# A change to a kernel

A Trainium2 kernel in Tile. Each change is traced through the code before it is run; then its result is given, and at the end why.

## The inputs

From the reference program:

~~~python
D_MODEL = 1024
BATCH = 1
SEQ = 256
DEPTH = 2
CHUNK = 64
HEAD_DIM = 64
EPS = 1e-6
ATTN_HEADS = 8
ATTN_WIDTH = ATTN_HEADS * HEAD_DIM
LEFT_CHUNKS = 8
BAND_CHUNKS = LEFT_CHUNKS + 1
BAND_LEN = BAND_CHUNKS * CHUNK
MAX_REL = 128
REL_TABLE = MAX_REL + CHUNK
SSM_WIDTH = D_MODEL // 4
SSM_GROUP = 16
SSM_GROUPS = SSM_WIDTH // SSM_GROUP
SSM_STATE = 64
DT_MIN = 1e-3
DT_MAX = 1e-1
RET_HEADS = 4
RET_WIDTH = RET_HEADS * HEAD_DIM
ROPE_BASE = 10000.0
MIX_WIDTH = ATTN_WIDTH + SSM_WIDTH + RET_WIDTH
IN_WIDTH = 3 * ATTN_WIDTH + SSM_WIDTH + 4 * RET_WIDTH
N_GROUPS = 4
EXPERTS_PER_GROUP = 8
N_EXPERTS = N_GROUPS * EXPERTS_PER_GROUP
TOP_K = 2
EXPERT_FF = 256
kernel_name = "hybrid_streaming_encoder_hmoe"
~~~

The reference program's inputs, by name, type and shape:

~~~text
x: float32 [1, 256, 1024]
c: float32 [1, 1024]
norm1_g: float32 [2, 1024]
norm2_g: float32 [2, 1024]
w_ada: float32 [2, 1024, 6144]
b_ada: float32 [2, 6144]
w_in: float32 [2, 1024, 2816]
attn_rel_bias: float32 [2, 8, 192]
ssm_a_re: float32 [2, 16, 64]
ssm_a_im: float32 [2, 16, 64]
ssm_log_dt: float32 [2, 16]
ssm_b_re: float32 [2, 16, 64, 16]
ssm_b_im: float32 [2, 16, 64, 16]
ssm_c_re: float32 [2, 16, 16, 64]
ssm_c_im: float32 [2, 16, 16, 64]
ssm_d: float32 [2, 256]
ssm_w_glu: float32 [2, 256, 256]
ssm_b_glu: float32 [2, 256]
ret_gn_g: float32 [2, 256]
w_out: float32 [2, 1024, 1024]
moe_w_group: float32 [2, 1024, 4]
moe_b_group: float32 [2, 4]
moe_w_expert: float32 [2, 1024, 32]
moe_b_expert: float32 [2, 32]
moe_w_gate: float32 [2, 32, 1024, 256]
moe_w_up: float32 [2, 32, 1024, 256]
moe_w_down: float32 [2, 32, 256, 1024]
final_g: float32 [1024]
~~~

## The kernel

This version passes the check below. Parts that the changes do not touch are left out, as marked.

~~~python
import collections
import contextlib
import numpy as np
import concourse.bacc as bacc
import concourse.bass as bass
import concourse.tile as tile
from concourse import mybir
from concourse.bass_utils import run_bass_kernel_spmd
F32 = mybir.dt.float32
F32R = mybir.dt.float32r
BF16 = mybir.dt.bfloat16
I32 = mybir.dt.int32
AF = mybir.ActivationFunctionType
ALU = mybir.AluOpType
AX = mybir.AxisListType
L = 2
S = 256
D = 1024
NE = 32
CAP = 64
EPS = 1e-6
# ... lines 22 to 27 stand in the diff
        out[n] = (o, o + w)
        o += w
# ... lines 30 to 39 stand in the diff
    with tc.tile_pool(name="cp", bufs=1) as cp, tc.tile_pool(name="ring", bufs=NW) as ring, \
            tc.tile_pool(name="pp", bufs=2, space=bass.MemoryType.PSUM) as pp:
        cnt = [0]
        def nm(s):
            cnt[0] += 1
# ... lines 45 to 51 stand in the diff
        @contextlib.contextmanager
        def phase(name):
            with tc.tile_pool(name=nm(name), bufs=1, reuse_waits="tile") as a, \
                    tc.tile_pool(name=nm(name), bufs=1, reuse_waits="tile") as b:
                now[:] = name, a, b
                yield
        def sb(shape, tag, dt=F32):
            name, a, b = now
            return (a if tag in FIRST[name] else b).tile(shape, dt, name=nm(tag), tag=tag, bufs=BUFS[name].get(tag, 1))
        def tagged(tag):
            return lambda shape, dt=F32: sb(shape, tag, dt)
        b4, b2, y2, b1_ = (tagged(t) for t in ("b4", "b2", "y2", "b1"))
        def big(dt=F32):
            return sb([128, 2048], "big", dt)
        def early(dt=F32):
            return sb([128, 2048], "early", dt)
        def ps(tag):
            return pp.tile([128, 512], F32, name=nm(tag), tag=tag, bufs=2)
        def wload(src, t=None):
            if t is None:
                t = ring.tile([128, 2048], F32, name=nm("w"), tag="w")
            SP.dma_start(t, src)
            return t
        def dump(name, ap):
            if dbg is not None and name in dbg:
                SP.dma_start(O[name], ap)
        def load_ada(l, g):
            return [wload(I["w_ada"][l, k * 128:(k + 1) * 128, g * 2048:(g + 1) * 2048]) for k in range(8)]
        def load_ada_slot(l, g, k, t=None):
            return wload(I["w_ada"][l, k * 128:(k + 1) * 128, g * 2048:(g + 1) * 2048], t)
        ahead = {}
        def load_win(l, i):
            return ahead.pop((l, i), None) or wload(I["win"][l, i])
        def load_wout(l, j):
            t = ring.tile([128, 2048], F32, name=nm("w"), tag="w")
            SP.dma_start(t.rearrange("p (k n) -> p k n", k=2),
                         I["w_out"][l, j * 256:(j + 1) * 256].rearrange("(k p) n -> p k n", p=128))
# ... lines 89 to 106 stand in the diff
        ada0 = load_ada(0, 0)
        x = cp.tile([128, 2, 1024], F32, name="x")
        A.dma_start(x, I["x"].rearrange("o (t p) d -> p (o t) d", p=128))
        par, prb = {}, {}
        def load_par(l, eng):
            par[l] = sb([128, NPAR], "par")
            eng.dma_start(par[l], I["par"][l])
        def load_prb(l, eng):
            prb[l] = cp.tile([128, NPRB], F32, name=f"prb{l}", tag="prb")
            eng.dma_start(prb[l], I["prb"][l])
        load_prb(0, A)
        def C(n):
            return cst[:, CST[n][0]:CST[n][1]]
        def Pm(l, n):
            if n in PRB:
                return prb[l][:, PRB[n][0]:PRB[n][1]]
            if n in PAR:
                return par[l][:, PAR[n][0]:PAR[n][1]]
            w = (CST[n][1] - CST[n][0]) // L
            return cst[:, CST[n][0] + l * w:CST[n][0] + (l + 1) * w]
        ident = C("ident")
# ... lines 128 to 132 left out
        V.tensor_copy(tri_bf, C("tri"))
        th = cp.tile([128, 8], F32, name="cth")
        A.activation(th, C("c"), AF.Tanh, scale=0.5)
        c1 = cp.tile([128, 8], F32, name="cc1")
        V.scalar_tensor_tensor(c1, th, 1.0, C("c"), op0=ALU.add, op1=ALU.mult)
        V.tensor_scalar(c1, c1, 0.5, None, op0=ALU.mult)
        modT = [cp.tile([128, 48], F32, name=f"modT{l}") for l in range(L)]
        def ada_mm(acc, k, w):
            for t in range(4):
                PE.matmul(acc[32 * t:32 * t + 32, :], c1[:, k:k + 1].to_broadcast([128, 32]), w[:, t * 512:(t + 1) * 512],
                          start=(k == 0), stop=(k == 7), tile_position=(0, 32 * t))
        def ada(l, g, wt):
            acc = ps("ac")
# ... lines 146 to 149 left out
        def ada_slot(l, j):
            g, k = 1 + j // 8, j % 8
            if k == 0:
                ada_acc[l, g] = ps("ac")
            acc = ada_acc[l, g]
            w = ahead.pop((l, "ada", j), None) or load_ada_slot(l, g, k)
# ... lines 156 to 158 left out
        def ada_row(acc):
            row = y2([128, 512])
            A.activation(row, acc, AF.Copy)
            return row
        def ada_finish(l, g, row):
            tp = ps("tr")
            for f in range(4):
                PE.transpose(tp[:, f * 128:(f + 1) * 128], row[:, f * 128:(f + 1) * 128], ident)
            V.tensor_tensor(modT[l][:, g * 16:(g + 1) * 16].rearrange("p (t f) -> p t f", t=4),
                            tp.rearrange("p (f t r) -> p t f r", f=4, t=4)[:, :, :, 0],
                            Pm(l, "bada")[:, g * 16:(g + 1) * 16].rearrange("p (t f) -> p t f", t=4), op=ALU.add)
        def mod(l, i):
            return modT[l][:, i * 8:(i + 1) * 8]
        def gate_row(l, i, dst, h):
            p = ps("tr")
            for f in range(4):
                col = modT[l][:, i * 8 + h * 4 + f:i * 8 + h * 4 + f + 1]
                PE.matmul(p[:, f * 128:(f + 1) * 128], col.to_broadcast([128, 128]), ident, start=True, stop=True)
            A.activation(dst[:, h * 512:(h + 1) * 512], p, AF.Copy)
        def rsqrt(v, w, tag):
            y = sb([128, w], tag + "y")
            G.tensor_tensor(y, v, mhalf[:, :w], op=ALU.pow)
            t = sb([128, w], tag + "t")
            V.tensor_tensor(t, y, y, op=ALU.mult)
# ... lines 183 to 199 stand in the diff
            MAGIC = 12582912.0
            V.tensor_scalar(dst, src, scale, MAGIC, op0=ALU.mult, op1=ALU.add)
            V.tensor_scalar(dst, dst, -MAGIC, None, op0=ALU.add)
        LN2H, LN2L = 0.693359375, -2.12194440e-4
        COEF = [1.0 / 5040, 1.0 / 720, 1.0 / 120, 1.0 / 24, 1.0 / 6, 0.5, 1.0]
        def expm1(src, w, tag):
            xx = sb([128, w], tag + "x")
            V.tensor_scalar(xx, src, -87.3, 88.0, op0=ALU.max, op1=ALU.min)
# ... lines 208 to 233 left out
        C2 = float(np.float32(TWO_PI - 6.28125).view(np.uint32) & np.uint32(0xFFFFF000))
        C2 = float(np.uint32(np.float32(TWO_PI - 6.28125).view(np.uint32) & np.uint32(0xFFFFF000)).view(np.float32))
        C3 = float(np.float32(TWO_PI - C1 - C2))
        PI = 3.1415925
        def mod2pi(dst, src, n):
            round_(n, src, 1.0 / TWO_PI)
            V.scalar_tensor_tensor(dst, n, -C1, src, op0=ALU.mult, op1=ALU.add)
            V.scalar_tensor_tensor(dst, n, -C2, dst, op0=ALU.mult, op1=ALU.add)
            V.scalar_tensor_tensor(dst, n, -C3, dst, op0=ALU.mult, op1=ALU.add)
            V.tensor_scalar(dst, dst, PI, -PI, op0=ALU.min, op1=ALU.max)
        def sincos(sn, cs, ang, half, neg=False):
            A.activation(sn, ang, AF.Sin, scale=(-1.0 if neg else 1.0))
            A.activation(half, ang, AF.Sin, scale=0.5)
# ... lines 247 to 255 left out
        def s5_prep():
            ldt = C("ldt")
            _, dt = expm1(ldt, 16, "e1")
            live = sb([128, 16], "live")
# ... lines 260 to 262 left out
            V.tensor_tensor(zr, C("are"), dt, op=ALU.mult)
# ... lines 264 to 271 left out
            cs = sb([128, 16], "pcs")
# ... lines 273 to 279 left out
            m2 = sb([128, 16], "m2")
            t = sb([128, 16], "m2t")
            V.tensor_tensor(m2, C("are"), C("are"), op=ALU.mult)
# ... lines 283 to 286 left out
            V.tensor_tensor(t, nr, C("are"), op=ALU.mult)
# ... lines 288 to 290 left out
            V.tensor_tensor(t, ni, C("are"), op=ALU.mult)
# ... lines 292 to 297 left out
            t16 = C("t16")[:, None, :].to_broadcast([128, 16, 16])
# ... lines 299 to 305 left out
        def s5_layer_prep(l):
# ... lines 307 to 311 left out
            for q in range(2):
                b1 = b1_([128, 8, 32])
                b2 = b1_([128, 8, 32])
# ... lines 315 to 318 left out
                p = ps("tr")
# ... lines 320 to 329 left out
        def s5(l, prep, uT, yT):
            E_, z_, end = {}, {}, {}
            def tables(st):
# ... lines 333 to 339 left out
                gs = crs_s[:, q, :].unsqueeze(2).to_broadcast([128, 16, 16])
# ... lines 341 to 348 left out
            def inner(st0):
                bus = [ps("sc").rearrange("p (h s) -> p h s", h=2) for _ in range(2)]
                for c in range(2):
                    for i, bu in enumerate(bus):
                        o, h = 32 * ((st0 + i) % 4), st0 // 4
                        PE.matmul(bu[:, c], prep[0][c][o:o + 32, h, :], uT[o:o + 32, h, :], start=True, stop=True,
                                  tile_position=(o, 0))
                for i, bu in enumerate(bus):
                    scan(st0 + i, bu)
            def scan(st, bu):
                q = l * 8 + st
                E = E_.pop(st)
                m1 = b2([128, 2, 256])
                m2 = b2([128, 2, 256])
# ... lines 363 to 375 left out
            def outer(st):
# ... lines 377 to 380 left out
                dst = end["y"][o:o + 32, st // 4, :]
# ... lines 382 to 414 left out
        def attention(l, qT, kT, v, bias, yT):
            bv = bias.rearrange("p (h k) -> p h k", h=8)
            s_, p_, o_ = {}, {}, {}
            def scores(hp):
                scs = [ps("sc") for _ in range(2)]
                for a, b, q0, k1 in ((0, 256, 128, 256), (256, 384, 0, 128)):
                    for j, sc in enumerate(scs):
                        o = slice(64 * j, 64 * j + 64)
                        PE.matmul(sc[:, a:b], qT[o, hp, q0:q0 + 128], kT[o, hp, 0:k1], start=True, stop=True,
                                  tile_position=(64 * j, 0))
# ... lines 425 to 439 left out
            def turn(h):
                s = s_.pop(h)
                tp = ps("tr")
# ... lines 443 to 447 left out
            def mix(h):
                hp, o = h // 2, 64 * (h % 2)
                if h % 2 == 0:
                    o_[hp] = ps("ac")
                op, pT = o_[hp], p_.pop(h)
                hc = slice(h * 64, h * 64 + 64)
                PE.matmul(op[o:o + 64, 0:256], v[:, 0, hc], pT[:, 0:256], start=True, stop=False,
                          tile_position=(0, o), skip_group_check=True)
                PE.matmul(op[o:o + 64, 128:256], v[:, 1, hc], pT[:, 256:384], start=False, stop=True,
                          tile_position=(0, o), skip_group_check=True)
# ... lines 458 to 461 left out
        def retention(l, qkr, vgr, yT):
            cos = C("cos").rearrange("p (t f) -> p t f", t=2)
            sin = C("sin").rearrange("p (t f) -> p t f", t=2)
# ... lines 465 to 483 left out
            def turn(t):
                af = T_.pop(("a", t)).rearrange("p h f -> p (h f)")
                tp = ps("tr")
# ... lines 487 to 491 left out
            def scores(c):
                scs = [ps("sc") for _ in range(2)]
                kTr, qTr = T_["k"], T_["q"]
                for a, b, k0, q0 in ((0, 256, 0, 0), (256, 384, 128, 128)):
                    for j, sc in enumerate(scs):
                        o = slice(64 * j, 64 * j + 64)
                        PE.matmul(sc[:, a:b], kTr[o, c, k0:k0 + 128], qTr[o, c, q0:256], start=True, stop=True,
                                  tile_position=(64 * j, 0))
# ... lines 500 to 503 left out
                yp = ps("tr")
# ... lines 505 to 527 left out
            def out(t):
                tg = T_.pop(("g", t))
                tp = ps("tr")
# ... lines 531 to 551 left out
        def product(a, get_w, ks, turned, evac, step, banks=None, last=True):
# ... lines 553 to 555 left out
            def half(i, t):
                k = ks[i]
                first, end = banks is None and i == 0, last and i == n - 1
# ... lines 559 to 587 left out
        def mixing(l, pre, xn):
# ... lines 589 to 591 left out
            def run(g):
                for f, args in todo.pop(g, ()):
                    f(*args)
            with tc.manual_schedule(engines={mybir.EngineType.PE}):
# ... lines 596 to 613 left out
                    p = ps("tr").rearrange("p (c s) -> p c s", c=2)
# ... lines 615 to 675 left out
                def attend():
                    bias = wload(I["bias"][l])
# ... lines 678 to 690 left out
                for b, (turned, evac) in enumerate(((False, to_token(qkr)), (False, to_token(vgr)), (True, to_q), (True, to_k),
                                                    (False, to_token(v)))):
                    product(h2, get_win(b), range(8), turned, evac, lambda i: run(8 * b + i))
                for g in sorted(todo):
                    run(g)
# ... lines 696 to 698 left out
                gr1 = b4([128, 1024])
                gr2 = cp.tile([128, 1024], F32, name=nm("gr2"), tag="gr2")
# ... lines 701 to 706 left out
                fill += [(gate_row, (l, i, d, h)) for i, d in ((2, gr1), (5, gr2)) for h in range(2)]
# ... lines 708 to 715 left out
                def to_x(h):
                    hs = slice(h * 512, (h + 1) * 512)
                    def evac(t, p):
                        tmp = y2([128, 512])
                        V.tensor_tensor(tmp, p, gr1[:, hs], op=ALU.mult)
                        V.tensor_tensor(x[:, t, hs], x[:, t, hs], tmp, op=ALU.add)
# ... lines 722 to 726 left out
            return gr2
        a2s, rbs = {}, {}
        def route_prep(l):
            wr = Pm(l, "wr").rearrange("p (k n) -> p k n", k=8)
            sh2 = mod(l, 3)
            a2 = a2s[l] = cp.tile([128, 8], F32, name=nm("a2"), tag="a2")
            V.scalar_tensor_tensor(a2, mod(l, 4), 1.0, Pm(l, "g2n"), op0=ALU.add, op1=ALU.mult)
            p = ps("tr")
            for k in range(8):
                o = 64 * (k % 2)
                PE.matmul(p[o:o + 64, 0:1], wr[:, k, :], sh2[:, k:k + 1], start=(k < 2), stop=(k >= 6), tile_position=(0, o))
            lc = cp.tile([128, 1], F32, name=nm("lc"), tag="lc")
            A.activation(lc, p[:, 0:1], AF.Copy)
            V.tensor_tensor(wr, wr, a2.unsqueeze(2).to_broadcast([128, 8, 64]), op=ALU.mult)
# ... lines 741 to 752 stand in the diff
                for t in range(2):
# ... lines 754 to 775 stand in the diff
            def first_max(src, n, w, desc, tag):
                m = sb([128, n], tag + "m")
                V.tensor_reduce(m, src, axis=AX.X, op=ALU.max)
                eq = sb([128, n, w], tag + "e")
                V.tensor_tensor(eq, src, m.unsqueeze(2).to_broadcast([128, n, w]), op=ALU.is_equal)
                V.tensor_tensor(eq, eq, desc[:, None, :].to_broadcast([128, n, w]), op=ALU.mult)
                f = sb([128, n], tag + "f")
                V.tensor_reduce(f, eq, axis=AX.X, op=ALU.max)
                oh = sb([128, n, w], tag + "o")
                V.tensor_tensor(oh, eq, f.unsqueeze(2).to_broadcast([128, n, w]), op=ALU.is_equal)
# ... lines 786 to 805 stand in the diff
            PE.matmul(pq[:, 32:64], tri_bf, mb[:, 1], start=False, stop=True)
            posm = sb([128, 2, 32], "posm")
            V.tensor_tensor(posm, pq[:, 0:64].rearrange("p (t e) -> p t e", t=2), mb, op=ALU.mult)
            cmi = sb([128, 1], "cmi", dt=I32)
            comb = sb([128, 2, 32], "comb")
            filler(2)
            def weights():
                pc = ps("ac")
                PE.matmul(pc[:, 0:32], ones_bf, mb[:, 0], start=True, stop=False)
                PE.matmul(pc[:, 0:32], ones_bf, mb[:, 1], start=False, stop=True)
# ... lines 816 to 843 stand in the diff
                D_ = Dm[blk] = b4([128, 2, 512], F32R)
                for t in range(2):
                    V.tensor_tensor(D_[:, t].rearrange("p (e s) -> p e s", e=8),
                                    C("iota")[:, None, :].to_broadcast([128, 8, CAP]),
                                    posm[:, t, es].unsqueeze(2).to_broadcast([128, 8, CAP]), op=ALU.is_equal)
# ... lines 849 to 855 stand in the diff
                    h = b2([128, 512])
                    if c % 2:
                        A.activation(h, p, AF.Identity, bias=sh2[:, c:c + 1], scale=a2[:, c:c + 1])
                    else:
                        V.tensor_scalar(h, p, a2[:, c:c + 1], sh2[:, c:c + 1], op0=ALU.mult, op1=ALU.add)
                    hg[blk, c] = h
            def slots(pr):
                blk, po, e0 = pr // 4, pr % 4 * 128, pr * 2
                Dc = b1_([128, 2, 128])
                for t in range(2):
                    G.tensor_tensor(Dc[:, t].rearrange("p (e s) -> p e s", e=2),
                                    Dm[blk][:, t, po:po + 128].bitcast(F32).rearrange("p (e s) -> p e s", e=2),
                                    comb[:, t, e0:e0 + 2].unsqueeze(2).to_broadcast([128, 2, CAP]), op=ALU.mult)
                tp = ps("tr")
                for t in range(2):
                    PE.transpose(tp[:, t * 128:(t + 1) * 128], Dc[:, t], ident)
                cw = sb([128, 1], "cw")
                V.tensor_reduce(cw, tp[:, 0:256], axis=AX.X, op=ALU.add)
                sT = b1_([128, 256], F32R)
                V.tensor_scalar(sT, tp[:, 0:256], 0.0, None, op0=ALU.is_gt)
                return cw, sT
            def gate_up(pr, cw):
# ... lines 878 to 896 stand in the diff
                act = b1_([128, 256])
                V.scalar_tensor_tensor(act, gu[:, 256:512], cw, si, op0=ALU.mult, op1=ALU.mult)
                return act
            def turned(act):
                tq = ps("tr")
                for f in range(2):
                    PE.transpose(tq[:, f * 128:(f + 1) * 128], act[:, f * 128:(f + 1) * 128], ident)
                aT = b1_([128, 256])
                A.activation(aT, tq[:, 0:256], AF.Copy)
                return aT
# ... lines 907 to 924 stand in the diff
                    y = y2([128, 512])
                    V.tensor_tensor(y, yp[h], gr2[:, h * 512:(h + 1) * 512], op=ALU.mult)
                    if whole:
                        out.append((y, None))
                        continue
                    yh = y2([128, 512], F32R)
                    yl = y2([128, 512], F32R)
                    A.activation(yh, y, AF.Copy)
                    V.tensor_tensor(yl, y, yh.bitcast(F32), op=ALU.subtract)
                    out.append((yh, yl))
                return out
            def scatter(sT, ys, whole=False):
# ... lines 937 to 943 stand in the diff
                        else:
                            PE.matmul(p, to, yh, start=True, stop=False)
                            PE.matmul(p, to, yl, start=False, stop=True)
                        V.tensor_tensor(x[:, t, hs], x[:, t, hs], p, op=ALU.add)
            if not ahead:
                for pr in prs:
                    if pr % 4 == 0:
                        gather(pr // 4)
                    cw, sT = slots(pr)
# ... lines 953 to 980 stand in the diff
                    ada_mm(acc, k, w)
                    if k == 7:
                        ada_finish(l + 1, 0, ada_row(acc))
                del nxt[:n]
            sh2, a2 = mod(l, 3), a2s[l]
            with tc.manual_schedule(engines={mybir.EngineType.PE}):
                posm, comb, cmi, r, weights = route(l, filler)
            xhi = big(F32R).rearrange("p (t d) -> p t d", t=2)
            xlo = big(F32R).rearrange("p (t d) -> p t d", t=2)
            for t in range(2):
                for h in range(2):
                    hs = slice(h * 512, (h + 1) * 512)
                    if t and h:
                        G.tensor_scalar(xhi[:, t, hs], x[:, t, hs], r[:, t:t + 1], None, op0=ALU.mult)
                    else:
# ... lines 996 to 1014 stand in the diff
            for j in range(6):
                ahead[n, "ada", j] = load_ada_slot(n, 1, j)
            ahead[n, 0] = load_win(n, 0)
        with phase("prep"):
            s5_prep()
        for l in range(depth):
            more = l + 1 < depth
            with phase("mix"):
                if l == 0:
                    xn0 = rms_x()
                    ada(l, 0, ada0)
                gr2 = mixing(l, lambda: s5_layer_prep(l), xn0 if l == 0 else None)
            with phase("moe"):
                moe(l, gr2, more)
            if more:
                load_prb(l + 1, SP)
        with phase("fin"):
# ... lines 1032 to 1038 stand in the diff
                    V.scalar_tensor_tensor(o[:, t, hs], x[:, t, hs], r[:, t:t + 1], fg[:, hs], op0=ALU.mult, op1=ALU.mult)
                    SP.dma_start(O["out"].rearrange("o (t p) d -> p (o t) d", p=128)[:, t, hs], o[:, t, hs])
def _constants():
    f = np.float32
    p = np.arange(128)
    inv = f(10000.0) ** (-np.arange(32, dtype=f) / f(32))
    ang = (np.arange(S, dtype=f)[:, None] * inv[None, :]).astype(f)
    cos = np.cos(ang).astype(f).reshape(2, 128, 32).transpose(1, 0, 2).reshape(128, 64)
    sin = np.sin(ang).astype(f).reshape(2, 128, 32).transpose(1, 0, 2).reshape(128, 64)
    lg = np.log1p(-np.exp2(-5.0 - np.arange(4, dtype=np.float64)))
    dec = np.zeros((128, 4, 384), f)
    for col0, jo, io, n in ((0, 0, 0, 256), (256, 128, 128, 128)):
        diff = (io + np.arange(n))[None, :] - (jo + p)[:, None]
        for h in range(4):
            dec[:, h, col0:col0 + n] = np.where(diff >= 0, np.exp(lg[h] * np.maximum(diff, 0)) * 0.125, 0.0)
# ... lines 1054 to 1063 stand in the diff
def prepare(inp):
    f = np.float32
    inp = {k: np.asarray(v) for k, v in inp.items()}
    def col(a, n):
        return a.reshape(n, 128).T
    def states(a):
        return a.reshape(L, 8, 2, 64).transpose(2, 3, 0, 1).reshape(128, 16)
    cst = np.zeros((128, NCST), f)
    vals, dec = _constants()
    vals["c"] = col(inp["c"][0], 8)
    vals["are"] = states(inp["ssm_a_re"])
    vals["aim"] = states(inp["ssm_a_im"])
    vals["ldt"] = states(np.broadcast_to(inp["ssm_log_dt"][:, :, None], (L, 16, 64)))
    vals["g1n"] = col(inp["norm1_g"], 16)
    vals["g2n"] = col(inp["norm2_g"], 16)
    vals["bada"] = col(inp["b_ada"], 96)
    for n, (a, b) in CST.items():
        cst[:, a:b] = vals[n]
# ... lines 1082 to 1091 stand in the diff
            a = inp[src][l].transpose(perm).reshape(8, 2, 64, 16)
            z = np.zeros((2, 64, 8, 2, 16), f)
            for j in range(2):
                z[j, :, :, j, :] = a[:, j].transpose(1, 0, 2)
            v[n] = z.reshape(128, 256)
        for n, (a, b) in PAR.items():
            par[l][:, a:b] = v[n]
        for n, (a, b) in PRB.items():
            prb[l][:, a:b] = v[n]
    w = inp["w_in"]
    win = np.empty((L, 11, 128, 2048), f)
    def cols(l, a, b):
        return w[l][:, a:b].reshape(8, 128, b - a).transpose(1, 0, 2)
    for l in range(L):
        win[l, 0] = cols(l, 1536, 1792).reshape(128, 2048)
        for j, a in enumerate((1792, 2304, 0, 512, 1024)):
            c = cols(l, a, a + 512)
            for i in range(2):
                win[l, 1 + 2 * j + i] = c[:, 4 * i:4 * i + 4].reshape(128, 2048)
    rb = inp["attn_rel_bias"]
    q = np.arange(128)[:, None]
    k = np.arange(128)[None, :]
    off = np.clip(k - 128 - q, -128, 63) + 128
    dia = np.clip(k - q, -128, 63) + 128
    bias = np.stack([rb[:, :, off], rb[:, :, dia]], axis=2)
    bias = np.ascontiguousarray(bias.transpose(0, 3, 1, 2, 4)).reshape(L, 128, 2048)
    wgu = np.empty((L, NE, 2, 128, 4, 512), f)
    for n, o in (("moe_w_gate", 0), ("moe_w_up", 256)):
        wgu[..., o:o + 256] = inp[n].reshape(L, NE, 2, 4, 128, 256).transpose(0, 1, 2, 4, 3, 5)
    return {"x": inp["x"], "cst": cst, "par": par, "prb": prb, "decay": dec, "w_ada": inp["w_ada"], "win": win, "bias": bias,
            "w_out": inp["w_out"], "wgu": wgu.reshape(L, NE, 2, 128, 2048), "moe_w_down": inp["moe_w_down"],
            "final_g": inp["final_g"]}
def kernel(**inputs):
    arrays = prepare(inputs)
    nc = bacc.Bacc("TRN2", target_bir_lowering=False, num_devices=1)
    I = {}
    feed = {}
    for n, a in arrays.items():
        a = np.ascontiguousarray(a)
        feed[f"in_{n}_dram"] = a
        I[n] = nc.dram_tensor(f"in_{n}_dram", a.shape, mybir.dt.from_np(a.dtype), kind="ExternalInput").ap()
    O = {"out": nc.dram_tensor("out_0_dram", (1, S, D), F32, kind="ExternalOutput").ap()}
    with tile.TileContext(nc) as tc:
        body(tc, I, O)
    r = run_bass_kernel_spmd(nc, [feed], core_ids=[0])
    return r.results[0]["out_0_dram"]
~~~

## The check

Each version is built for the chip and then run in the instruction-level simulator with its race detector on. The run must end, and the outputs must be finite and agree with the reference within bounds. A version can fail by a data race, a semaphore race, a deadlock, NaN or inf, wrong values, a read of memory that it has not written, or a refusal by the build. The simulator fills memory that was never written with NaN and refuses most reads of bytes that still belong to an earlier tile. Tile gives a tile its slot at its first write; tiles of one tag take their slots in the order in which the code first writes them, while other ready work may be reordered; a deadlock over slots is found when the kernel is built.

## Change 1, to the kernel above

~~~diff
--- before.py
+++ after.py
@@ -22,6 +22,7 @@
 PRIO = 200
 NW = 5
 NW2 = 8
+NW3 = 1
 def _cols(spec):
     out, o = {}, 0
     for n, w in spec:
@@ -30,10 +31,10 @@
     return out, o
 PAR, NPAR = _cols([("bglu", 2), ("dskip", 2), ("gng", 2), ("bre", 256), ("bim", 256), ("cre", 256), ("cim", 256),
                    ("wglu", 512)])
-PRB, NPRB = _cols([("rb", 36), ("wr", 512)])
+PRB, NPRB = _cols([("rb", 40), ("wr", 512)])
 CST, NCST = _cols([("c", 8), ("g1n", 16), ("g2n", 16), ("bada", 96), ("are", 16), ("aim", 16), ("ldt", 16),
-                   ("ident", 128), ("tri", 128), ("iota", 64), ("d4", 4), ("d8", 8), ("cos", 64), ("sin", 64),
-                   ("t16", 16), ("fold", 36)])
+                   ("ident", 128), ("tri", 128), ("iota", 64), ("d8", 8), ("cos", 64), ("sin", 64),
+                   ("t16", 16), ("fold", 40)])
 def body(tc, I, O, dbg=None, depth=L):
     nc = tc.nc
     V, G, A, PE, SP = nc.vector, nc.gpsimd, nc.scalar, nc.tensor, nc.sync
@@ -45,7 +46,7 @@
             return f"{s}_{cnt[0]}"
         BUFS = {"mix": {"early": 3, "b2": 12, "bT": 2, "r4": 2, "big": 2, "b4": 4, "y2": 9, "b1": 8, "wh": 5,
                         "mx": 4, "smx": 4},
-                "moe": {"ring2": NW2, "big": 4, "b4": 2, "b2": 8, "y2": 6, "b1": 10, "cw": 3},
+                "moe": {"ring2": NW2, "ring3": NW3, "big": 2, "b4": 2, "b2": 9, "y2": 6, "b1": 10, "cw": 3},
                 "prep": {"b1": 4}, "fin": {"big": 1, "b4": 1}}
         FIRST = {"mix": {"early", "par", "b2", "bT", "uT", "r4"}, "moe": {"ring2"}, "prep": set(), "fin": set()}
         now = [None, None, None]
@@ -89,18 +90,28 @@
             return t
         turn = [0]
         def wslot():
+            i = turn[0] % (NW + NW2 + NW3)
             turn[0] += 1
-            if turn[0] * NW2 // (NW + NW2) != (turn[0] - 1) * NW2 // (NW + NW2):
+            if i < NW2:
                 return sb([128, 2048], "ring2")
-            return ring.tile([128, 2048], F32, name=nm("w"), tag="w")
-        def load_gu(l, e, i, eng=SP, alloc=None):
-            t = alloc() if alloc else wslot()
-            eng.dma_start(t, I["wgu"][l, e, i])
+            if i < NW2 + NW:
+                return ring.tile([128, 2048], F32, name=nm("w"), tag="w")
+            return sb([128, 2048], "ring3")
+        def load_gu(l, e, i):
+            t = wslot()
+            SP.dma_start(t, I["wgu"][l, e, i])
+            return t.rearrange("p (k n) -> p k n", k=4)
+        def load_wd(l, e):
+            t = wslot()
+            SP.dma_start(t.rearrange("p (k n) -> p k n", k=2), I["moe_w_down"][l, e].rearrange("(k p) n -> p k n", p=128))
+            return t.rearrange("p (c n) -> p c n", c=4)
+        def part_gu(l, e, k):
+            t = b2([128, 512])
+            A.dma_start(t, I["wgu"][l, e, k // 4][:, k % 4 * 512:(k % 4 + 1) * 512])
             return t
-        def load_wd(l, e, eng=SP, alloc=None):
-            t = alloc() if alloc else wslot()
-            eng.dma_start(t.rearrange("p (k n) -> p k n", k=2),
-                          I["moe_w_down"][l, e].rearrange("(k p) n -> p k n", p=128))
+        def part_wd(l, e, f, h):
+            t = b2([128, 512])
+            A.dma_start(t, I["moe_w_down"][l, e, f * 128:(f + 1) * 128, h * 512:(h + 1) * 512])
             return t
         cst = cp.tile([128, NCST], F32, name="cst")
         A.dma_start(cst, I["cst"])
@@ -183,17 +194,17 @@
             V.scalar_tensor_tensor(t, t, -0.5, v, op0=ALU.mult, op1=ALU.mult)
             V.scalar_tensor_tensor(y, t, 1.5, y, op0=ALU.add, op1=ALU.mult)
             return y
-        def rms_scale(scr, halves=((0, 0), (0, 1), (1, 0), (1, 1))):
+        def rms_scale(scr):
             ss = sb([128, 2, 2], "ss")
-            for h, t in halves:
-                hs = slice(h * 512, (h + 1) * 512)
-                A.activation(scr[:, t, hs], x[:, t, hs], AF.Square, accum_out=ss[:, t, h:h + 1])
+            for h in range(2):
+                for t in range(2):
+                    A.activation(scr, x[:, t, h * 512:(h + 1) * 512], AF.Square, accum_out=ss[:, t, h:h + 1])
             v = sb([128, 2], "ssv")
             V.tensor_tensor(v, ss[:, :, 0], ss[:, :, 1], op=ALU.add)
             V.tensor_scalar(v, v, 1.0 / D, EPS, op0=ALU.mult, op1=ALU.add)
             return rsqrt(v, 2, "rr")
         def rms(dst):
-            r = rms_scale(dst)
+            r = rms_scale(dst[:, 0, 0:512])
             V.tensor_scalar(dst[:, 0], x[:, 0], r[:, 0:1], None, op0=ALU.mult)
             A.activation(dst[:, 1], x[:, 1], AF.Copy, scale=r[:, 1:2])
         def round_(dst, src, scale):
@@ -741,12 +752,12 @@
             rbs[l] = lc
         def route_bias(l):
             p = ps("tr")
-            PE.matmul(p[:, 0:36], rbs[l].to_broadcast([128, 128]), C("fold"), start=True, stop=True)
-            V.tensor_tensor(Pm(l, "rb"), Pm(l, "rb"), p[:, 0:36], op=ALU.add)
+            PE.matmul(p[:, 0:40], rbs[l].to_broadcast([128, 128]), C("fold"), start=True, stop=True)
+            V.tensor_tensor(Pm(l, "rb"), Pm(l, "rb"), p[:, 0:40], op=ALU.add)
         def route(l, filler):
             wr = Pm(l, "wr").rearrange("p (k n) -> p k n", k=8)
-            xT = big().rearrange("p (c s) -> p c s", c=8)
-            r = rms_scale(big().rearrange("p (t d) -> p t d", t=2))
+            xT = [b2([128, 2, 256]) for _ in range(4)]
+            r = rms_scale(y2([128, 512]))
             pl = ps("sc")
             for c in range(0, 8, 2):
                 p = ps("tr").rearrange("p (c s) -> p c s", c=2)
@@ -754,22 +765,22 @@
                     for j in range(2):
                         PE.transpose(p[:, j, t * 128:(t + 1) * 128], x[:, t, (c + j) * 128:(c + j + 1) * 128], ident)
                 if c % 4:
-                    V.tensor_copy(xT[:, c:c + 2], p)
+                    V.tensor_copy(xT[c // 2], p)
                 else:
-                    A.activation(xT[:, c:c + 2], p, AF.Copy)
+                    A.activation(xT[c // 2], p, AF.Copy)
                 if c == 2:
                     filler(1)
             for k in range(8):
                 o = 64 * (k % 2)
-                PE.matmul(pl[o:o + 64, 0:256], wr[:, k, :], xT[:, k], start=(k < 2), stop=(k >= 6), tile_position=(0, o))
+                PE.matmul(pl[o:o + 64, 0:256], wr[:, k, :], xT[k // 2][:, k % 2], start=(k < 2), stop=(k >= 6), tile_position=(0, o))
             lt = b1_([128, 256])
             A.activation(lt, pl[:, 0:256], AF.Copy)
             tp = ps("tr")
             for t in range(2):
-                PE.matmul(tp[:, t * 36:(t + 1) * 36], lt[:, t * 128:(t + 1) * 128], C("fold"), start=True, stop=True)
-            lg = sb([128, 2, 36], "lg")
+                PE.matmul(tp[:, t * 40:(t + 1) * 40], lt[:, t * 128:(t + 1) * 128], C("fold"), start=True, stop=True)
+            lg = sb([128, 2, 40], "lg")
             for t in range(2):
-                V.scalar_tensor_tensor(lg[:, t], tp[:, t * 36:(t + 1) * 36], r[:, t:t + 1], Pm(l, "rb"),
+                V.scalar_tensor_tensor(lg[:, t], tp[:, t * 40:(t + 1) * 40], r[:, t:t + 1], Pm(l, "rb"),
                                        op0=ALU.mult, op1=ALU.add)
             dump(f"lg{l}", lg)
             filler(5)
@@ -786,20 +797,18 @@
                 return m, oh
             def flat(a):
                 return a.rearrange("p n e -> p (n e)")
-            ev = sb([128, 8, 8], "ev")
-            V.tensor_copy(ev.rearrange("p (t g) e -> p t (g e)", t=2), lg[:, :, 4:36])
-            m1, oh1 = first_max(ev, 8, 8, C("d8"), "a")
-            ev2 = sb([128, 8, 8], "ev2")
+            ev = lg.rearrange("p t (g e) -> p (t g) e", e=8)
+            m1, oh1 = first_max(ev, 10, 8, C("d8"), "a")
+            ev2 = sb([128, 10, 8], "ev2")
             V.scalar_tensor_tensor(flat(ev2), flat(oh1), -1e30, flat(ev), op0=ALU.mult, op1=ALU.add)
-            m2, oh2 = first_max(ev2, 8, 8, C("d8"), "b")
-            gl = lg[:, :, 0:4]
-            gm, oh4 = first_max(gl, 2, 4, C("d4"), "g")
-            o4 = oh4.rearrange("p t g -> p (t g)").unsqueeze(2).to_broadcast([128, 8, 8])
-            mask = sb([128, 8, 8], "mask")
-            V.tensor_tensor(mask, oh1, oh2, op=ALU.add)
+            m2, oh2 = first_max(ev2, 10, 8, C("d8"), "b")
+            def experts_of(a, w):
+                return a.rearrange("p (t g) e -> p t g e", t=2)[:, :, 0:4, 0:w]
+            o4 = oh1.rearrange("p (t g) e -> p t g e", t=2)[:, :, 4, 0:4].unsqueeze(3).to_broadcast([128, 2, 4, 8])
+            mask = sb([128, 10, 8], "mask")
+            V.tensor_tensor(flat(mask), flat(oh1), flat(oh2), op=ALU.add)
             mb = sb([128, 2, 32], "mb", dt=BF16)
-            mb3 = mb.rearrange("p t (g e) -> p (t g) e", g=4)
-            V.tensor_tensor(mb3, mask, o4, op=ALU.mult)
+            V.tensor_tensor(mb.rearrange("p t (g e) -> p t g e", g=4), experts_of(mask, 8), o4, op=ALU.mult)
             pq = ps("tr")
             PE.matmul(pq[:, 0:32], tri_bf, mb[:, 0], start=True, stop=True)
             PE.matmul(pq[:, 32:64], ones_bf, mb[:, 0], start=True, stop=False)
@@ -816,28 +825,29 @@
                 cm = sb([128, 1], "cm")
                 V.tensor_reduce(cm, pc[:, 0:32], axis=AX.X, op=ALU.max)
                 V.tensor_copy(cmi, cm)
+                m5 = m1.rearrange("p (t g) -> p t g", t=2)
                 ge = sb([128, 2, 4], "ge")
-                V.tensor_tensor(ge, gl, gm.unsqueeze(2).to_broadcast([128, 2, 4]), op=ALU.subtract)
-                e = sb([128, 2, 4], "ee")
+                V.tensor_tensor(ge, lg[:, :, 32:36], m5[:, :, 4:5].to_broadcast([128, 2, 4]), op=ALU.subtract)
+                e = sb([128, 2, 5], "ee")
                 V.tensor_tensor(e.rearrange("p t g -> p (t g)"), m2, m1, op=ALU.subtract)
                 A.activation(ge, ge, AF.Exp)
                 A.activation(e, e, AF.Exp)
                 gs = sb([128, 2], "gs")
                 V.tensor_reduce(gs, ge, axis=AX.X, op=ALU.add)
-                w1 = sb([128, 2, 4], "w1")
+                w1 = sb([128, 2, 5], "w1")
                 V.tensor_scalar(w1, e, 1.0, None, op0=ALU.add)
-                V.tensor_tensor(w1, w1, gs.unsqueeze(2).to_broadcast([128, 2, 4]), op=ALU.mult)
+                V.tensor_tensor(w1, w1, gs.unsqueeze(2).to_broadcast([128, 2, 5]), op=ALU.mult)
                 V.reciprocal(w1, w1)
-                w2 = sb([128, 2, 4], "w2")
+                w2 = sb([128, 2, 5], "w2")
                 V.tensor_tensor(w2, w1, e, op=ALU.mult)
-                c3 = comb.rearrange("p t (g e) -> p (t g) e", g=4)
-                for oh, w in ((oh1, w1), (oh2, w2)):
-                    V.tensor_tensor(oh, oh, w.rearrange("p t g -> p (t g)").unsqueeze(2).to_broadcast([128, 8, 8]),
+                wa, both = sb([128, 10, 8], "wa"), sb([128, 10, 8], "both")
+                for o, oh, w in ((wa, oh1, w1), (both, oh2, w2)):
+                    V.tensor_tensor(o, oh, w.rearrange("p t g -> p (t g)").unsqueeze(2).to_broadcast([128, 10, 8]),
                                     op=ALU.mult)
-                V.tensor_tensor(oh1, oh1, oh2, op=ALU.add)
-                V.tensor_tensor(c3, oh1, o4, op=ALU.mult)
+                V.tensor_tensor(flat(both), flat(both), flat(wa), op=ALU.add)
+                V.tensor_tensor(comb.rearrange("p t (g e) -> p t g e", g=4), experts_of(both, 8), o4, op=ALU.mult)
             return posm, comb, cmi, r, weights
-        def experts(posm, comb, xhi, xlo, a2, sh2, gr2, get_gu, get_wd, prs, ahead=True, after=None):
+        def experts(posm, comb, xhi, xlo, a2, sh2, gr2, l, prs, ahead=True, after=None, between=None):
             hg, Dm = {}, {}
             def gather(blk):
                 es = slice(blk * 8, blk * 8 + 8)
@@ -849,7 +859,7 @@
                 if blk == 0 and after:
                     after()
                 for c in range(8):
-                    p = ps("tr")
+                    p = ps(("tr", "ac")[c // 2 % 2])
                     cs = slice(c * 128, (c + 1) * 128)
                     for i, (a, t) in enumerate(((xhi, 0), (xhi, 1), (xlo, 0), (xlo, 1))):
                         PE.matmul(p, a[:, t, cs], D_[:, t], start=(i == 0), stop=(i == 3))
@@ -878,19 +888,16 @@
                 blk, po, e0 = pr // 4, pr % 4 * 128, pr * 2
                 gu = ps("mm")
                 w = {}
+                order = [(k, j) for j in range(2) for k in range(8)]
                 if ahead:
                     for i in range(2):
                         for j in range(2):
-                            w[j, i] = get_gu(e0 + j, i)
-                    order = [(k, j) for k in range(8) for j in range(2)]
-                else:
-                    order = [(k, j) for j in range(2) for k in range(8)]
+                            w[j, i] = load_gu(l, e0 + j, i)
+                    order.sort()
                 for k, j in order:
-                    if (j, k // 4) not in w:
-                        w[j, k // 4] = get_gu(e0 + j, k // 4)
                     o = 64 * j
                     PE.matmul(gu[o:o + 64, :], hg[blk, k][:, po + o:po + o + 64],
-                              w[j, k // 4].rearrange("p (k n) -> p k n", k=4)[:, k % 4, :],
+                              w[j, k // 4][:, k % 4] if ahead else part_gu(l, e0 + j, k),
                               start=(k == 0), stop=(k == 7), tile_position=(0, o))
                 si = b1_([128, 256])
                 A.activation(si, gu[:, 0:256], AF.Silu)
@@ -907,18 +914,14 @@
             def down(pr, aT, whole=False):
                 e0 = pr * 2
                 yp = [ps("sc") for _ in range(2)]
-                wd = [None, None]
+                order = [(h, f, j) for j in range(2) for h in range(2) for f in range(2)]
                 if ahead:
-                    wd = [get_wd(e0 + j) for j in range(2)]
-                    order = [(h, f, j) for h in range(2) for f in range(2) for j in range(2)]
-                else:
-                    order = [(h, f, j) for j in range(2) for h in range(2) for f in range(2)]
+                    wd = [load_wd(l, e0 + j) for j in range(2)]
+                    order.sort()
                 for h, f, j in order:
-                    if wd[j] is None:
-                        wd[j] = get_wd(e0 + j)
                     o = 64 * j
                     PE.matmul(yp[h][o:o + 64, :], aT[:, f * 128 + o:f * 128 + o + 64],
-                              wd[j][:, f * 1024 + h * 512:f * 1024 + (h + 1) * 512],
+                              wd[j][:, 2 * f + h] if ahead else part_wd(l, e0 + j, f, h),
                               start=(f == 0), stop=(f == 1), tile_position=(0, o))
                 out = []
                 for h in range(2):
@@ -937,7 +940,7 @@
                 for h, (yh, yl) in enumerate(ys):
                     hs = slice(h * 512, (h + 1) * 512)
                     for t in range(2):
-                        p = ps("ac")
+                        p = ps(("ac", "tr")[h])
                         to = sT[:, t * 128:(t + 1) * 128]
                         if whole:
                             PE.matmul(p, to.bitcast(F32), yh, start=True, stop=True)
@@ -953,28 +956,32 @@
                     scatter(sT, down(pr, turned(gate_up(pr, cw))))
                 return
             sTs, ys, aT = {}, {}, {}
-            final = prs[-1] == 15
             def front(pr):
                 cw, sTs[pr] = slots(pr)
                 return gate_up(pr, cw)
-            with tc.manual_schedule(engines={mybir.EngineType.PE}):
-                for i, pr in enumerate(prs):
-                    first, end = pr % 4 == 0, pr == 15
-                    if first:
-                        gather(pr // 4)
-                    elif not end:
-                        act = front(pr)
-                    if i >= 2:
-                        scatter(sTs[pr - 2], ys[pr - 2])
-                    if i >= 1:
-                        ys[pr - 1] = down(pr - 1, aT[pr - 1])
-                    if first or end:
-                        act = front(pr)
-                    aT[pr] = turned(act)
-                scatter(sTs[pr - 1], ys[pr - 1])
-                scatter(sTs[pr], down(pr, aT[pr], final), final)
+            def run(prs):
+                with tc.manual_schedule(engines={mybir.EngineType.PE}):
+                    for pr in prs:
+                        if pr % 4 == 0:
+                            gather(pr // 4)
+                        if pr < 15:
+                            act = front(pr)
+                        if pr - 2 in ys:
+                            scatter(sTs[pr - 2], ys.pop(pr - 2))
+                        if pr >= 1:
+                            ys[pr - 1] = down(pr - 1, aT[pr - 1])
+                        if pr == 15:
+                            act = front(pr)
+                        aT[pr] = turned(act)
+                    scatter(sTs[pr - 1], ys.pop(pr - 1))
+                    if pr == 15:
+                        scatter(sTs[15], down(15, aT[15], True), True)
+            run(prs[:8])
+            between()
+            run(prs[8:])
         def moe(l, gr2, more):
-            nxt = [(k, load_ada_slot(l + 1, 0, k, sb([128, 2048], "ring2"))) for k in range(8)] if more else []
+            turn[0] = 0
+            nxt = [(k, load_ada_slot(l + 1, 0, k, wslot())) for k in range(8)] if more else []
             acc = ps("ac") if more else None
             def filler(n):
                 for k, w in nxt[:n]:
@@ -996,19 +1003,15 @@
                         A.activation(xhi[:, t, hs], x[:, t, hs], AF.Copy, scale=r[:, t:t + 1])
                     V.scalar_tensor_tensor(xlo[:, t, hs], x[:, t, hs], r[:, t:t + 1], xhi[:, t, hs].bitcast(F32),
                                            op0=ALU.mult, op1=ALU.subtract)
-            main = lambda prs: experts(posm, comb, xhi, xlo, a2, sh2, gr2, lambda e, i: load_gu(l, e, i),
-                                       lambda e: load_wd(l, e), prs, after=weights)
-            main(range(0, 8))
-            n = nc.values_load(cmi[0:1, 0:1], min_val=0, max_val=S)
-            with tc.If(n > CAP):
-                posr = sb([128, 2, 32], "posr")
-                V.tensor_copy(posr, posm)
-                with tc.For_i(0, S // CAP - 1, 1):
-                    V.tensor_scalar(posr, posr, -float(CAP), None, op0=ALU.add)
-                    experts(posr, comb, xhi, xlo, a2, sh2, gr2,
-                            lambda e, i: load_gu(l, e, i, eng=A, alloc=big),
-                            lambda e: load_wd(l, e, eng=A, alloc=big), range(16), ahead=False)
-            main(range(8, 16))
+            def overflow():
+                n = nc.values_load(cmi[0:1, 0:1], min_val=0, max_val=S)
+                with tc.If(n > CAP):
+                    posr = sb([128, 2, 32], "posr")
+                    V.tensor_copy(posr, posm)
+                    with tc.For_i(0, S // CAP - 1, 1):
+                        V.tensor_scalar(posr, posr, -float(CAP), None, op0=ALU.add)
+                        experts(posr, comb, xhi, xlo, a2, sh2, gr2, l, range(16), ahead=False)
+            experts(posm, comb, xhi, xlo, a2, sh2, gr2, l, range(16), after=weights, between=overflow)
             if more:
                 fetch(l + 1)
         def fetch(n):
@@ -1032,7 +1035,7 @@
             fg = b4([128, 1024])
             A.dma_start(fg, bass.AP(tensor=I["final_g"].tensor, offset=0, ap=[[0, 128], [1, 1024]]))
             o = big().rearrange("p (t d) -> p t d", t=2)
-            r = rms_scale(o)
+            r = rms_scale(o[:, 0, 0:512])
             for h in range(2):
                 hs = slice(h * 512, (h + 1) * 512)
                 for t in range(2):
@@ -1054,10 +1057,9 @@
     out = {
         "ident": np.eye(128, dtype=f), "tri": (p[:, None] <= p[None, :]).astype(f),
         "iota": np.broadcast_to(np.arange(1, CAP + 1, dtype=f), (128, CAP)),
-        "d4": np.broadcast_to(np.arange(4, 0, -1).astype(f), (128, 4)),
         "d8": np.broadcast_to(np.arange(8, 0, -1).astype(f), (128, 8)),
         "cos": cos, "sin": sin,
-        "fold": (p[:, None] % 64 == np.arange(36)[None, :]).astype(f),
+        "fold": (p[:, None] % 64 == np.arange(40)[None, :]).astype(f),
         "t16": np.broadcast_to(np.arange(16, dtype=f), (128, 16)),
     }
     return out, dec.reshape(128, -1)
@@ -1082,10 +1084,10 @@
     par = np.zeros((L, 128, NPAR), f)
     prb = np.zeros((L, 128, NPRB), f)
     for l in range(L):
-        wr = np.concatenate([inp["moe_w_group"][l], inp["moe_w_expert"][l], np.zeros((D, 28), f)], axis=1)
-        rb = np.concatenate([inp["moe_b_group"][l], inp["moe_b_expert"][l]])
+        wr = np.concatenate([inp["moe_w_expert"][l], inp["moe_w_group"][l], np.zeros((D, 28), f)], axis=1)
+        rb = np.concatenate([inp["moe_b_expert"][l], inp["moe_b_group"][l], np.full(4, -1e30, f)])
         v = {"bglu": col(inp["ssm_b_glu"][l], 2), "dskip": col(inp["ssm_d"][l], 2), "gng": col(inp["ret_gn_g"][l], 2),
-             "rb": np.broadcast_to(rb, (128, 36)), "wr": wr.reshape(8, 128, 64).transpose(1, 0, 2).reshape(128, 512),
+             "rb": np.broadcast_to(rb, (128, 40)), "wr": wr.reshape(8, 128, 64).transpose(1, 0, 2).reshape(128, 512),
              "wglu": inp["ssm_w_glu"][l].reshape(2, 128, 256).transpose(1, 0, 2).reshape(128, 512)}
         for n, src, perm in (("bre", "ssm_b_re", (0, 1, 2)), ("bim", "ssm_b_im", (0, 1, 2)),
                              ("cre", "ssm_c_re", (0, 2, 1)), ("cim", "ssm_c_im", (0, 2, 1))):
~~~

### Trace

1. The hunks in order.
- Constants: `NW3 = 1`; `rb` and `fold` go from 36 to 40 columns; `d4` is dropped.
- BUFS "moe": `ring3` 1 is new, `big` 4→2, `b2` 8→9.
- `wslot` becomes an explicit rotation; `load_gu`/`load_wd` return views; `part_gu`/`part_wd` load [128,512] pieces into `b2` on the ACT queue.
- `rms_scale` squares four times into one [128,512] scratch.
- `route`: `xT` becomes four `b2` tiles, scratch is `y2`, logits are 40 wide.
- Selection: ten rows of eight, the group row as row 4 of each token tile.
- `weights`: five-wide weights; new tiles `wa` and `both`.
- `gather` alternates PSUM tags tr/ac; `scatter` uses ac for h=0 and tr for h=1.
- `gate_up`/`down`: new views, and the orders are written another way.
- `experts`: `run(prs[:8])`, `between()`, `run(prs[8:])`.
- `moe`: `nxt` through `wslot`; overflow becomes a function.
- `prepare`: experts first, then groups, four biases of -1e30.

2. Column layout. `wr` is 32+4+28 = 64 columns and `rb` is 32+4+4 = 40. `fold` is `p % 64 == arange(40)`, so a matmul with it adds both 64-row halves and keeps columns 0..39. Columns 36..39 have zero weights, so `route_bias` adds 0 and `lg` holds 0·r − 1e30, finite. `tp` uses columns 0..79 of a 512-column bank. Every column of `lg` is written by the two `scalar_tensor_tensor` calls before `ev` reads it.

3. Selection. `ev = lg.rearrange("p t (g e) -> p (t g) e", e=8)`: strides t=40, g=8 merge into ten rows. Rows 4 and 9 hold four group logits and four of -1e30. `first_max` finds the largest, multiplies by `d8` (8..1) to take the first among ties, and rebuilds a one-hot; f is at least 1, so zeros never match. Does a padding column win? Only if all group logits were below -1e30; no. `ev2` has -1e30 plus a logit in the chosen column; the second maximum of the group row is the second group, finite. `m2 - m1` is at most 0, so its exp is in [0,1]; the unused fifth weight is finite as well.

4. Do the reads of `oh1` survive? `o4` is a view of `oh1` and is read again at the end of `weights`. The old code multiplied `oh1` in place. The new one writes `wa` and `both` from `((wa, oh1, w1), (both, oh2, w2))`, then adds them in `flat(both)`; `oh1` is never rewritten. The expert-row weight is 1/((1+e)·gs), and `gs` comes from `lg[:, :, 32:36]` less `m5[:, :, 4:5]`, the group maximum. Same formula as before.

5. Operand shapes. `o4` is [128,2,4,8] with steps 40, 1, 0; `experts_of(mask, 8)` has steps 40, 8, 1 (the last two merge); `mb` and `comb` are contiguous. That is at most three free dimensions. The Trainium skill, in the page on DVE scalar operands and state, names the tensor_tensor layout as three 3-D patterns, and the SBUF page takes partitions separately through a channel count. Three free dimensions fit. All are SBUF operands starting at partition 0.

6. `xT`. Tile c//2 is written with [128,2,256] from `p`; it is read as `xT[k // 2][:, k % 2]`: k=0 gives tile 0 half 0, k=3 tile 1 half 1, k=7 tile 3 half 1. All were written at c=0,2,4,6. Four of nine `b2` slots are used, freed by the `pl` matmuls that precede any gather on the PE.

7. `rms_scale`. Four squares overwrite one scratch; only `accum_out` into four distinct columns of `ss` is used. Each overwrite is write-after-write, which Tile tracks. In `rms` the scratch is `dst[:, 0, 0:512]`, later rewritten wholly by the scale. In the fin phase it is `o[:, 0, 0:512]`, also rewritten. A hidden caller of the removed `halves` argument cannot be seen; lines outside the diff are stated to be untouched, and the printed calls pass one argument.

8. `big` with 2 slots: the printed moe users are `xhi` and `xlo`; the route and overflow users are gone. Space: `big` gives back 16 KiB, `ring3` takes 8, `b2` takes 2, and the small tiles grow by well under 4 KiB. The total shrinks.

9. Weight rotation. `turn[0] = 0`, then `nxt` takes i=0..7, all `ring2`; the next five are `ring`, the fourteenth `ring3`. In layer 1 `nxt` is empty and the first load takes `ring2`. Can slots lock? Loads go in code order: gu(1), wd(0), gu(2), wd(1); PE is scheduled in code order and consumes gate_up(1), down(0), gate_up(2), down(1). At pr=15, wd(14) then gu(15) matches as well. At most four tiles are needed at once out of fourteen, and each tag is freed in its writing order. The `nxt` tiles are consumed by filler(1), (5), (2) = 8, before the expert loads need them.

10. Views. `load_wd` returns c=4 pieces; `wd[j][:, 2*f+h]` starts at f·1024+h·512, as before. `order.sort()` gives k-major (k,j) and h,f,j, as before. `part_gu` takes columns k%4·512 of half k//4; `part_wd` rows f·128 and columns h·512. Both agree with the full tiles.

11. `b2` in the overflow loop. `gather` holds 8 `hg` tiles; the ninth slot carries the pieces one at a time. Does a piece starve? Piece k waits for matmul k−1, which needs only `hg` and its own piece. `hg` of block 1 is first written after the last piece of `down(3)` and after gate_up(3) released block 0. Before the loop, main block 1's `hg` is released by gate_up(7), inside `run(prs[:8])`. No cycle.

12. The seam. First run, pr=7: front(7), scatter(5), down(6), turned(7), then scatter(6). Left live: `aT[7]` and `sTs[7]`, two of ten `b1` slots. In overflow one pair needs Dc, sT, si, act, aT: five; 7 ≤ 10. `y2` is empty at the seam. pr=8: gather(2), front(8), `ys[6]` already popped so no scatter, down(7). pr=9: scatter(7). End: pr=15 scatters 13, then 14, then 15 with `whole`. Each pair is scattered once.

13. Steady `b1` count: sT for pr−2, pr−1, pr, aT for pr−1, plus Dc, si, act, aT: eight of ten. `y2`: scatter(pr−2) frees four before down(pr−1) needs them; six suffice.

14. PSUM tags, two slots each. `ac`: ada's `acc` closes in the fillers; `pc` is written at gather(0) before its c=2 tile and drained by `V.tensor_reduce` and its copy. In scatter, h=1 takes two `tr` tiles between the `tp` of slots and `tq`; each is drained by a vector add that depends on no later PE work. Live tiles own distinct banks, Tile orders accesses to one bank of a tile, and the matmuls here all have `lhsT` starting at partition 0 (one row tile), so no collision. `cmi` is written in `weights`, before `values_load`.

15. Weighing. No fault was found. The riskiest new access is the later read of `oh1` through `o4`, closed by the separate `wa` and `both`; next is the single spare `b2` slot in overflow, closed by step 11. The remaining doubt is in lines left out that might use `halves`, and in builder limits. The forecast is a pass.

Verdict before the run: it passes the check (chance of passing: 83 in 100).

### Result

The version deadlocked.

~~~text
DeadlockException: Deadlock detected!
Tile b1_670_2886 (needed by I-2811, BassTileConditionalBlock from kernel.py::1008) is waiting for a slot of tag 'b1' of pool 'moe_361' (bufs=10); only 2 of that tag's slots are held (by b1_624_2702, b1_647_2778), but this control-flow block can't start until as many are free as its body uses.
Tile w_1515_5247 (needed by I-5248, InstDMACopy from kernel.py::102) is waiting for a slot of tag 'w' of pool 'ring' (bufs=5); all of that tag's slots are held by w_1463_5087, w_1498_5203, w_1499_5205, w_1513_5243, w_1514_5245.
Tile ring3_1516_5249 (needed by I-5250, InstDMACopy from kernel.py::102) is waiting for a slot of tag 'ring3' of pool 'moe_361' (bufs=1); all of that tag's slots are held by ring3_1464_5089.
Tile ring2_1525_5289 (needed by I-5290, InstDMACopy from kernel.py::106) is waiting for a slot of tag 'ring2' of pool 'moe_360' (bufs=8); all of that tag's slots are held by ring2_1465_5091, ring2_1466_5093, ring2_1471_5117, ring2_1472_5119, ring2_1486_5157, ring2_1487_5159, ring2_1488_5161, ring2_1489_5163.
If the tiles on a line above must be live at the same time, raise bufs= for their tag or give some of them another tag.
  line 1136, in kernel: with tile.TileContext(nc) as tc:
~~~

## Trying a fix

The first line is the fault: block I-2811, the overflow `tc.If`, waits on tag `b1`, bufs=10, with b1_624_2702 and b1_647_2778 held. These are likely `sTs[7]` and `aT[7]`: `run(prs[:8])` leaves both for `down(7)` and `scatter(7)` in `run(prs[8:])`, behind `between()`. The body draws five `b1` tiles per pair over sixteen pairs. Step 12 counts one pair, 7 of 10, but the block claims all the slots its body uses at once, and eight free ones are too few. The `w`, `ring3` and `ring2` lines are loads backed up behind it. The split at `between()` sets it off. A repair can keep carried tiles out of the body's tags. More `b1` slots could be claimed by the body too; draining pair 7 gives up the carry. A tag of their own keeps it.

~~~diff
--- before.py
+++ after.py
@@ -47,5 +47,5 @@
         BUFS = {"mix": {"early": 3, "b2": 12, "bT": 2, "r4": 2, "big": 2, "b4": 4, "y2": 9, "b1": 8, "wh": 5,
                         "mx": 4, "smx": 4},
-                "moe": {"ring2": NW2, "ring3": NW3, "big": 2, "b4": 2, "b2": 9, "y2": 6, "b1": 10, "cw": 3},
+                "moe": {"ring2": NW2, "ring3": NW3, "big": 2, "b4": 2, "b2": 9, "y2": 6, "b1": 10, "cw": 3, "seam": 2},
                 "prep": {"b1": 4}, "fin": {"big": 1, "b4": 1}}
         FIRST = {"mix": {"early", "par", "b2", "bT", "uT", "r4"}, "moe": {"ring2"}, "prep": set(), "fin": set()}
@@ -62,5 +62,5 @@
         def tagged(tag):
             return lambda shape, dt=F32: sb(shape, tag, dt)
-        b4, b2, y2, b1_ = (tagged(t) for t in ("b4", "b2", "y2", "b1"))
+        b4, b2, y2, b1_, seam = (tagged(t) for t in ("b4", "b2", "y2", "b1", "seam"))
         def big(dt=F32):
             return sb([128, 2048], "big", dt)
@@ -882,5 +882,5 @@
                 cw = sb([128, 1], "cw")
                 V.tensor_reduce(cw, tp[:, 0:256], axis=AX.X, op=ALU.add)
-                sT = b1_([128, 256], F32R)
+                sT = (seam if ahead and pr == 7 else b1_)([128, 256], F32R)
                 V.tensor_scalar(sT, tp[:, 0:256], 0.0, None, op0=ALU.is_gt)
                 return cw, sT
@@ -905,9 +905,9 @@
                 V.scalar_tensor_tensor(act, gu[:, 256:512], cw, si, op0=ALU.mult, op1=ALU.mult)
                 return act
-            def turned(act):
+            def turned(act, alloc=b1_):
                 tq = ps("tr")
                 for f in range(2):
                     PE.transpose(tq[:, f * 128:(f + 1) * 128], act[:, f * 128:(f + 1) * 128], ident)
-                aT = b1_([128, 256])
+                aT = alloc([128, 256])
                 A.activation(aT, tq[:, 0:256], AF.Copy)
                 return aT
@@ -973,5 +973,5 @@
                         if pr == 15:
                             act = front(pr)
-                        aT[pr] = turned(act)
+                        aT[pr] = turned(act, seam if pr == 7 else b1_)
                     scatter(sTs[pr - 1], ys.pop(pr - 1))
                     if pr == 15:
~~~

Pair 7 now holds two `seam` slots across the block, and the body draws none of that tag, so all ten `b1` slots can fall free. `hg`, `D_`, `cw` and the `y2` tiles of pair 6 have their last use before the seam. The two slots add 2 KiB per partition, within what `big` gave back. The remaining risk is a fault behind the deadlock, such as the body's single spare `b2` slot or the builder's limits on the new views. Chance of passing: 83 in 100.

The patched version passed the check.

The pass confirms that keeping `seam` tiles out of the body's tags lets the block start, and that the single spare `b2` slot and the new views hold. The patch moves only `sTs[7]` and `aT[7]` out of `b1`, so the pass also bears them out as the two holders. The patched version was not run on a chip. The patch cures the fault for the check, adds no order and keeps pair 7 carried past the block, at the price of 2 KiB per partition.

## Why change 1 failed

The deciding rule comes from the message: a conditional block "can't start until as many are free as its body uses", tag by tag. Slots whose last readers are held behind the block, and cannot be reordered ahead of it, can never be freed for it. Before the change, `main(range(0, 8))` ended with `scatter(sTs[pr], down(pr, aT[pr], final), final)`, so nothing of pair 7 crossed the block.

On a chip. The build stops while the instructions are being ordered, so no program exists and nothing reaches a chip.

The trace in hindsight. Step 12 is where the trace failed. It found the right tiles ("Left live: `aT[7]` and `sTs[7]`, two of ten `b1` slots") and then closed with "five; 7 ≤ 10". That treated the conditional body as if it drew slots one pair at a time, like straight-line code.

Step 11 reasoned in part the same way for `b2`: it followed pieces slot by slot inside the block. It did also ask whether block 1's `hg` tiles are released before the loop, which is the question that decides at a block's entry, and the pass of the patched version bears its finding out. Step 12 needed that question for `b1`.

The printed diff gave the sign. The removed schedule finished its last pair before the `If`; the new one finishes only pair 6 and places `between()` ahead of `down(7)`. Step 15 ranked the spare `b2` slot and the `oh1` read above this seam.

To carry over. When a change carries live tiles across a Tile control-flow block, compare, per tag, the slots still held with the slots the whole block uses, not with one iteration's live set. If the holders' last readers can run only after the block and the remaining slots are too few, the build deadlocks. Finish those readers first, or give the carried tiles a tag that the body does not use.
